# Hybrid block with bidirectional SSD, Fourier and gated mixing, convolutional FFN

A Trainium2 kernel in Tile, and a series of changes to it. Each change is traced through the code, then its result is given.

The kernel normalises and modulates a 1024 by 1024 activation, forms SSD, Fourier and gated-MLP branches from it, merges them through gates, and ends with a convolutional gated FFN and a final norm. The SSD runs over eight 128-token chunks in both directions, carrying a state per direction and adding intra-chunk products into `yacc`. Large products run on TensorE over float32r high and low parts, many of them as seven products on 2 by 2 blocks, accumulating in PSUM. ScalarE and VectorE evacuate PSUM, and intermediate gate blocks travel through DRAM tiles such as `Gd`. Tagged pools with a fixed number of slots hold the SBUF and PSUM tiles; the order comes from tracked reads and writes of each tile, with priorities and `issue_after` steering the schedule.

## The inputs

The reference program's inputs, by name, type and shape:

~~~text
x: float32 [1, 1024, 1024]
c: float32 [1, 1024]
ctx: float32 [1, 256, 1024]
c_ctx: float32 [1024]
w_mod: float32 [1, 1024, 6144]
b_mod: float32 [1, 6144]
norm1_w: float32 [1, 1024]
w_in: float32 [1, 1024, 7200]
ssd_conv_w: float32 [1, 5, 1536]
ssd_conv_b: float32 [1, 1536]
ssd_a_log: float32 [1, 2, 16]
ssd_dt_bias: float32 [1, 2, 16]
ssd_d: float32 [1, 16]
ssd_norm_w: float32 [1, 1024]
gmlp_w_s: float32 [1, 4, 128, 128]
gmlp_b_s: float32 [1, 4, 128]
w_ssd_o: float32 [1, 1024, 1024]
w_fft_o: float32 [1, 512, 1024]
w_gmlp_o: float32 [1, 512, 1024]
w_out: float32 [1, 1024, 1024]
norm2_w: float32 [1, 1024]
ffn_w_up: float32 [1, 1024, 5632]
ffn_conv_w: float32 [1, 3, 5632]
ffn_conv_b: float32 [1, 5632]
ffn_w_down: float32 [1, 2816, 1024]
final_norm_w: float32 [1024]
~~~

## The kernel

This version passes the check below. Parts that the changes do not touch are left out, as marked.

~~~python
import math
from contextlib import ExitStack, nullcontext
import concourse.bass as bass
import concourse.tile as tile
from concourse import mybir
from concourse._compat import with_exitstack
F32 = mybir.dt.float32
F32R = mybir.dt.float32r
AF = mybir.ActivationFunctionType
ALU = mybir.AluOpType
AX = mybir.AxisListType
P = 128
D = 1024
KT = D // P
L = 1024
LC = 256
NH = 16
NCH = L // P
D_FF = 2816
NFF = D_FF // P
EPS = 1e-6
NE, NO = 258, 256
GELU_C = 2.0 * math.sqrt(2.0 / math.pi)
T_XBC, T_Z, T_F, T_U, T_V, T_G = 0, 12, 20, 24, 28, 32
PRE, CRIT, CHAIN = 250, 200, 700
FF_CHUNKS = (6, 6, 4, 4, 2)
@with_exitstack
def hybrid_block_kernel(ctx: ExitStack, tc: tile.TileContext, a, dbg=None):
    nc = tc.nc
    V, S, G, PE, SY = nc.vector, nc.scalar, nc.gpsimd, nc.tensor, nc.sync
    def pool(name, bufs=1, **kw):
        return tc.alloc_tile_pool(name=name, bufs=bufs, **kw)
    const = pool("const")
    wpool = pool("wpool", bufs=6)
    mpool = pool("mpool", bufs=2)
    hpool = pool("hpool", bufs=16)
    tpool = pool("tpool", bufs=2, side="right")
    pss = pool("pss", bufs=1, space=bass.MemoryType.PSUM)
    psm = pool("psm", bufs=2, space=bass.MemoryType.PSUM)
    dram = pool("dram", space=bass.MemoryType.DRAM)
    def ps_big(name):
        return psm.tile([P, 1024], F32, tag="mm", name=name)
    def ps_small(name, tag="c"):
        return pss.tile([P, 512], F32, tag=tag, name=name)
    def load(shape, src, name, p=None):
        t = (p or const).tile(shape, F32, name=name, tag=name)
        SY.dma_start(t, src)
        return t
    def bc(ap, shape):
        return ap.broadcast_to(shape)
    cvec = load([P, KT, 2], a["cvec"], "cvec")
# ... lines 52 to 58 left out
    xT = [mpool.tile([P, 4, L], F32, tag="m", name=f"xT{i}") for i in range(2)]
# ... lines 60 to 62 left out
    def load_mod(k):
        r = []
        for i in range(2):
            wm = hpool.tile([P, 4, 256], F32, tag="h", name=f"wm{k}{i}")
            SY.dma_start(wm, a["wmod0"][k, :, 4 * i:4 * i + 4, :])
            r.append(wm)
        wm0.append(r)
# ... lines 70 to 72 left out
    ctxT = [tpool.tile([P, 4, LC], F32, tag="acc", name=f"ctxT{i}") for i in range(2)]
# ... lines 74 to 76 left out
    def wload(t):
        wraw[t] = wpool.tile([P, D], F32, tag="w", name=f"wx{t}r")
        SY.dma_start(wraw[t].rearrange("p (k c) -> p k c", k=KT), a["win"][T_XBC + t])
    wload(8)
    load_mod(1)
    wdr = ctxp.tile([P, KT, 32], F32, tag="tmp", name="wdr", bufs=2)
# ... lines 83 to 89 left out
    dtb = const.tile([P, 32], F32, name="dtb")
    SY.dma_start(dtb, a["dtbias"].partition_broadcast(P))
    aneg = const.tile([P, 32], F32, name="aneg")
# ... lines 93 to 95 left out
    expo = const.tile([P, 16], F32, name="expo")
    V.memset(expo, -0.5)
    sc_ = const.tile([P, KT, 2], F32, name="silc")
# ... lines 99 to 101 left out
    csp = const.tile([P, KT, 4], F32R, name="csp")
    S.activation(csp[:, :, 0:2], sc_, AF.Copy)
    V.tensor_tensor(csp[:, :, 2:4], sc_, csp.bitcast(F32)[:, :, 0:2], op=ALU.subtract)
    sel = const.tile([4, 2], F32, name="sel")
    V.tensor_tensor(sel, ident[0:4, 0:2], ident[0:4, 2:4], op=ALU.add)
    def late_consts():
        r = [load(sh, a[n], n) for sh, n in (([P, KT], "n2w"), ([P, KT], "nfw"), ([P, KT], "ssdd"), ([P, KT], "ssdn"),
                                             ([P, 44, 3], "fconvw"), ([P, 44], "fconvb"))]
        return r
    def wsplit(src, shape, name, lo_eng=None, raw=None):
# ... lines 112 to 114 left out
        r = wpool.tile([P, n], F32, tag="w", name=name + "r") if raw is None else raw
        h = wpool.tile([P, n], F32R, tag="w", name=name + "h")
        l = wpool.tile([P, n], F32R, tag="w", name=name + "l")
# ... lines 118 to 123 left out
    def win(t, name):
        with tc.high_priority(offset=PRE):
            return wsplit(a["win"][t], [P, KT, P], name)
# ... lines 127 to 137 left out
    def f32(t):
        return t.bitcast(F32)
    def halves(ps):
        return [(ps[:, 0:512], slice(0, 512)), (ps[:, 512:1024], slice(512, 1024))]
    def split(src, hi, lo, lo_eng=None):
        S.activation(hi, src, AF.Copy)
        return (lo_eng or G).tensor_tensor(lo, src, hi.bitcast(F32), op=ALU.subtract)
    last_op = {}
    def rstd_bcast(ss, n, dim, out, diag, tags, name, scale=1.0):
        v_ = const.tile([P, 16], F32, tag="rs_v", name="rv" + name, bufs=2)
        V.tensor_scalar(v_[:, 0:n], ss, scale / dim, EPS, op0=ALU.mult, op1=ALU.add)
        r_ = const.tile([P, 16], F32, tag="rs_r", name="rr" + name, bufs=2)
# ... lines 150 to 161 left out
    def tok_sums(ps, src, n, c0=0):
        for t in range(n):
            PE.matmul(ps[:, c0 + t:c0 + t + 1], src[:, t * P:(t + 1) * P], ones[:, 0:1], start=True, stop=True)
    psx = ps_small("psx", "c")
    qx = [tpool.tile([P, L], F32, tag=("tmp", "zz")[i], name=f"qx{i}", bufs=1) for i in range(2)]
    for k in range(KT):
# ... lines 168 to 171 left out
        q = s2.tile([P, L], F32, tag="CT", name=f"sqx{k}")
# ... lines 173 to 177 left out
    rbx = tpool.tile([P, L], F32, tag="tmp", name="rbx", bufs=1)
    dgx = tpool.tile([P, L], F32, tag="zz", name="dgx", bufs=1)
    with tc.high_priority(offset=CHAIN):
        rstd_bcast(ssx, NCH, float(D), rbx, dgx, ("y", "c2"), "x")
    hch = ctxp.tile([P, KT, LC], F32R, name="hch")
    hcl = ctxp.tile([P, KT, LC], F32R, name="hcl")
    pssc = ps_small("pssc", "c")
    qc = [[s2.tile([P, 2, LC], F32, tag=f"st{j}", name=f"qc{i}{j}") for j in range(2)] for i in range(2)]
# ... lines 186 to 195 left out
    rbc = ctxp.tile([P, LC], F32, tag="acc", name="rbc", bufs=2)
    dgc = ctxp.tile([P, LC], F32, tag="tmp", name="dgc", bufs=2)
    rstd_bcast(ssc, 2, float(D), rbc, dgc, ("y",), "c")
    psmod = ps_small("psmod", "t")
    mods = const.tile([P, KT, 2, 2], F32, name="mods")
    crow = [p_[0:4, 256:512] for p_ in (psmod, ps_small("psrow", "c"))]
    mrt = s2.tile([4, 2, 256], F32, tag="CT", name="mrow")
    mrow = [mrt[:, i, :] for i in range(2)]
    def mod_rows(k):
        for i in range(2):
            wm = wm0[k][i]
            wh = s2.tile([P, 4, 256], F32R, tag="BT", name=f"wmh{k}{i}")
            wl = s2.tile([P, 4, 256], F32R, tag="Bt", name=f"wml{k}{i}")
# ... lines 209 to 216 left out
    Hr = [dram.tile([P, L], F32, name=f"Hr{k}") for k in range(KT)]
# ... lines 218 to 220 left out
    for k in range(KT):
# ... lines 222 to 231 left out
        hh[k] = hpool.tile([P, L], F32R, tag="h", name=f"hh{k}")
        hl[k] = hpool.tile([P, L], F32R, tag="h", name=f"hl{k}")
# ... lines 234 to 253 left out
    hc = lambda k: (hch[:, k, :], hcl[:, k, :])
    def conv5(ps, n, t, acc):
        S.activation(acc, ps, AF.Identity, bias=cb_[:, t:t + 1], scale=cw[:, t, 2:3])
        for j in (1, 3, 0, 4):
            o = j - 2
            lo, hi = max(0, -o), min(n, n - o)
            V.scalar_tensor_tensor(acc[:, lo:hi], ps[:, lo + o:hi + o], cw[:, t, j:j + 1], acc[:, lo:hi],
                                   op0=ALU.mult, op1=ALU.add)
    def silu_half(dst, acc, tmp):
        S.activation(tmp, acc, AF.Tanh)
        V.scalar_tensor_tensor(dst, tmp, 1.0, acc, op0=ALU.add, op1=ALU.mult)
    def dt_chain(src, n, pl, nm, keep):
# ... lines 266 to 270 left out
        tl = lambda q: pl.tile(sh, F32, name=q + nm, tag=q + nm)
# ... lines 272 to 286 left out
        dt = keep.tile(sh, F32, name="dt" + nm, tag="dt" + nm)
# ... lines 288 to 296 left out
        cum = keep.tile(sh, F32, name="ncum" + nm, tag="ncum" + nm)
        wd = keep.tile(sh, F32, name="wd" + nm, tag="wd" + nm)
        et = keep.tile(sh, F32, name="et" + nm, tag="et" + nm)
# ... lines 300 to 308 left out
    Std = dram.tile([2, 2, P, 512], F32, name="Std")
    wdt = ctxp.tile([P, KT, 64], F32R, name="wdt")
    S.activation(wdt[:, :, 0:32], wdr, AF.Copy)
    G.tensor_tensor(wdt[:, :, 32:64], wdr, f32(wdt)[:, :, 0:32], op=ALU.subtract)
    def dt_mm(outs, xs):
        for k in range(KT):
            for q in range(2):
                for o, sl in outs:
                    PE.matmul(o, wdt[:, k, :], xs(k)[q][:, sl], start=k + q == 0, stop=k + q == KT)
    def ctx_dt():
        ps = ps_small("psdc", "y")
        dt_mm([(ps[0:64, 0:LC], slice(0, LC))], hc)
        s_ = ctxp.tile([64, LC], F32, tag="acc", name="dtc_s", bufs=2)
        S.activation(s_, ps[0:64, 0:LC], AF.Copy)
        _, _, wd, et, _ = dt_chain(s_, 2, ctxp, "c", ctxp)
        return wd, et
    def latent_dt():
        ps = [ps_small(f"psdl{q}", ("c", "c2")[q]) for q in range(2)]
        dt_mm([(ps[q][0:64, :], slice(512 * q, 512 * q + 512)) for q in range(2)], hx)
        s_ = tpool.tile([64, L], F32, tag="tmp", name="dt_s", bufs=1)
        for q in range(2):
            S.activation(s_[:, 512 * q:512 * q + 512], ps[q][0:64, :], AF.Copy)
        return dt_chain(s_, NCH, ddp, "l", sp)
    cm = []
    def ctx_post(t, ps):
        Xc, Bc = cm[0:2]
        acc_ = ctxp.tile([P, LC], F32, tag="acc", name=f"cacc{t}", bufs=2)
        tmp_ = ctxp.tile([P, LC], F32, tag="tmp", name=f"ctmp{t}", bufs=2)
# ... lines 337 to 344 left out
    def ctx_tile(t, wt=None):
        wt = wt or win(T_XBC + t, f"wc{t}")
        ps = ps_small(f"psc{t}", ("y", "c")[t % 2])
        mm3([(ps[:, 0:LC], slice(0, LC))], wt, hc, KT)
        ctx_post(t, ps)
# ... lines 350 to 366 left out
    Xd = [dram.tile([NCH, P, 512], F32, name=f"Xd{g}") for g in range(2)]
    Ud = [dram.tile([P, L], F32, name=f"Ud{g}") for g in range(4)]
    Fd = [dram.tile([P, L], F32, name=f"Fd{g}") for g in range(4)]
    yacc, scr = {}, {}
    def xbc_mm(t, ctx_too=False):
# ... lines 372 to 374 left out
        else:
            with tc.issue_after(last_op["hh"].ins):
                wt = win(T_XBC + t, f"wx{t}")
        ps = ps_big(f"psx{t}")
        mm3(halves(ps), wt, hx, KT)
        if not ctx_too:
            return ps, None
        pc = ps_small(f"psc{t}", "y")
        mm3([(pc[:, 0:LC], slice(0, LC))], wt, hc, KT)
        return ps, pc
    def xbc_post(t, ps, dst):
        ac = tpool.tile([P, L], F32, tag="acc", name=f"acc{t}")
        conv5(ps, L, t, ac)
        tm = tpool.tile([P, L], F32, tag="tmp", name=f"tmp{t}", bufs=1)
        silu_half(ac if dst is None else dst, ac, tm)
        return ac
    def tok_major(src, nm, dst, tags=("t", "t")):
        for i in range(2):
            p_ = ps_small(f"pst{nm}{i}", tags[i])
            for c in range(4):
                PE.transpose(out=p_[:, c * P:(c + 1) * P], in_=src[:, (4 * i + c) * P:(4 * i + c + 1) * P],
                             identity=ident)
            S.activation(dst[:, 4 * i:4 * i + 4, :], p_.rearrange("p (c x) -> p c x", c=4), AF.Copy)
    def f_tile(g):
        wt = win(T_F + g, f"wf{g}")
        ps = ps_big(f"psf{g}")
        mm3(halves(ps), wt, hx, KT)
        f_ = tpool.tile([P, L], F32, tag="tmp", name=f"fs{g}", bufs=1)
        S.activation(f_, ps, AF.Copy)
        SY.dma_start(Fd[g], f_)
    def bc_tiles(g):
        return (s2.tile([P, L], F32, tag="BT", name=f"BT{g}"), s2.tile([P, NCH, P], F32, tag="Bt", name=f"Bt{g}"),
                s2.tile([P, L], F32, tag="CT", name=f"CT{g}"))
    def x_tile(g, i, ctx_too=False):
# ... lines 409 to 415 left out
        xt_ = tpool.tile([P, NCH, P], F32, tag="tmp", name=f"xt{t}", bufs=1)
        tok_major(ac, f"x{t}", xt_, ("t", "c2" if ctx_too else "t"))
        SY.dma_start(Xd[g].rearrange("c p x -> p c x")[:, :, i * P:(i + 1) * P], xt_)
    def group_in(g, fill=()):
        fill = list(fill)
        def filler():
            if fill:
                fill.pop(0)()
        BT, Bt, CT = bc_tiles(g)
        xbc_post(8 + g, xbc_mm(8 + g)[0], BT)
        tok_major(BT, f"b{g}", Bt)
        filler()
        xbc_post(10 + g, xbc_mm(10 + g)[0], CT)
        filler()
        yacc[g] = mpool.tile([P, 4, L], F32, tag="m", name=f"yacc{g}")
        for i in range(4):
            x_tile(g, i)
            filler()
        return BT, Bt, CT
    def rload(c, d_, g, hg, nm, tag):
        r = s3.tile([P, 4, P], F32, tag=tag, name=f"{nm}{g}{c}{hg}")
        o = d_ * 16 + g * 8 + hg * 4
        SY.dma_start(r, Rd[c, o:o + 4, :].partition_broadcast(P))
        return r
    def decay_rows(c, d_, g):
        r = s3.tile([P, 4, P], F32, tag="ro", name=f"ro{d_}{g}{c}")
# ... lines 442 to 447 left out
    def y_view(g, c):
        return yacc[g][:, :, c * P:(c + 1) * P]
    def y_off(g, c, d_, st, CT, eng):
        ro = decay_rows(c, d_, g)
        po = ps_small(f"po{d_}{g}{c}", ("c", "c2")[d_])
        for i in range(4):
            PE.matmul(po[:, i * P:(i + 1) * P], st[:, i * P:(i + 1) * P], CT[:, c * P:(c + 1) * P],
                      start=True, stop=True)
        t = scr[d_, g][:, 0:512].rearrange("p (i q) -> p i q", i=4)
        V.tensor_tensor(t, po.rearrange("p (i q) -> p i q", i=4), ro, op=ALU.mult)
        yv = y_view(g, c)
        eng.tensor_tensor(yv, yv, t, op=ALU.add)
    def state_step(st, X, c, d_, g, Bt):
        o = d_ * 16 + g * 8
        xw = scr[d_, g][:, 512:1024].rearrange("p (h q) -> p h q", h=8)
        G.tensor_tensor(xw, X.rearrange("p (h q) -> p h q", h=8),
                        bc(wdl[:, c, o:o + 8].unsqueeze(2), [P, 8, 64]), op=ALU.mult)
        p_ = ps_small(f"pS{d_}{g}{c}", ("c", "c2")[d_])
        PE.matmul(p_, Bt[:, c, :], xw.rearrange("p h q -> p (h q)"), start=True, stop=True)
        ns = s2.tile([P, 512], F32, tag=f"st{d_}", name=f"st{d_}{g}{c}")
        G.tensor_tensor(ns.rearrange("p (h q) -> p h q", h=8), st.rearrange("p (h q) -> p h q", h=8),
                        bc(etl[:, c, o:o + 8].unsqueeze(2), [P, 8, 64]), op=ALU.mult)
        last_op["state"] = V.tensor_tensor(ns, ns, p_, op=ALU.add)
        return ns
    def xload(g, c, nm):
        X = s3.tile([P, 512], F32, tag="X" + nm, name=f"X{nm}{g}{c}", bufs=2 if nm == "f" else 1)
        SY.dma_start(X, Xd[g][c])
        return X
    def ssd_group(g, BT, Bt, CT):
        st0 = []
        for d_ in range(2):
            st0.append(s2.tile([P, 512], F32, tag=f"st{d_}", name=f"st{d_}{g}i"))
            SY.dma_start(st0[d_], Std[d_, g])
        stf, stb = st0
        scr[0, g] = tpool.tile([P, L], F32, tag="zz", name=f"scr0{g}", bufs=1)
        scr[1, g] = s3.tile([P, L], F32, tag="scr", name=f"scr1{g}", bufs=1)
        cbr = s3.tile([P, NCH, P], F32, tag="cbr", name=f"cbr{g}", bufs=1)
        pcb = ps_big(f"pcb{g}")
        for c in range(NCH):
            PE.matmul(pcb[:, c * P:(c + 1) * P], BT[:, c * P:(c + 1) * P], CT[:, c * P:(c + 1) * P],
                      start=True, stop=True)
        S.activation(cbr, pcb.rearrange("p (c q) -> p c q", c=NCH), AF.Copy)
        for c in range(NCH):
            X = xload(g, c, "f")
            cbm = s3.tile([P, 2, P], F32, tag="cbm", name=f"cbm{g}{c}", bufs=1)
            V.tensor_tensor(cbm, bc(cbr[:, c, :].unsqueeze(1), [P, 2, P]), msk, op=ALU.mult)
            y_off(g, c, 0, stf, CT, G)
            if c < NCH - 1:
                stf = state_step(stf, X, c, 0, g, Bt)
            py = ps_small(f"py{g}{c}", "y")
            for hg in range(2):
                E = rload(c, 0, g, hg, "rf", "rf")
                rs = rload(c, 1, g, hg, "rs", "rs")
                Gm = s3.tile([P, 4, P], F32, tag="G", name=f"G{g}{c}{hg}")
                for h in range(4):
                    f = g * 8 + hg * 4 + h
                    S.activation(E[:, h, :], E[:, h, :], AF.Identity, bias=ncum[:, c, f:f + 1])
                    V.scalar_tensor_tensor(E[:, h, :], rs[:, h, :], ncum[:, c, 16 + f:17 + f], E[:, h, :],
                                           op0=ALU.add, op1=ALU.min)
                    S.activation(Gm[:, h, :], cbm[:, 0, :], AF.Copy, scale=dtl[:, c, f:f + 1])
                S.activation(E, E, AF.Exp)
                for h in range(4):
                    f = g * 8 + hg * 4 + 16 + h
                    S.activation(rs[:, h, :], cbm[:, 1, :], AF.Copy, scale=dtl[:, c, f:f + 1])
                V.tensor_tensor(Gm, Gm, rs, op=ALU.add)
                V.tensor_tensor(E, E, Gm, op=ALU.mult)
                for h in range(4):
                    hd = (4 * hg + h) * 64
                    j = h % 2
                    i = 2 * hg + h // 2
                    PE.matmul(py[64 * j:64 * j + 64, i * P:(i + 1) * P], X[:, hd:hd + 64], E[:, h, :],
                              start=True, stop=True)
            yv = y_view(g, c)
            V.tensor_tensor(yv, py.rearrange("p (i q) -> p i q", i=4), yv, op=ALU.add)
            cb = NCH - 1 - c
            y_off(g, cb, 1, stb, CT, V)
            if cb > 0:
                Xb = xload(g, cb, "b")
                stb = state_step(stb, Xb, cb, 1, g, Bt)
# ... lines 527 to 531 left out
    cmt = mpool.tile([P, 4, L], F32, tag="m", name="ctxm")
# ... lines 533 to 540 left out
    Rd = dram.tile([NCH, 32, P], F32, name="Rd")
# ... lines 542 to 545 left out
    Rs_ = ddp.tile([P, 2, P], F32, tag="ul", name="Rs_")
    S.activation(Rs_, psr[:, 0:2 * P].rearrange("p (i q) -> p i q", i=2), AF.Copy)
    SY.dma_start(Rd.rearrange("(i c) h q -> (c h) i q", i=2), Rs_)
    yacc[0] = mpool.tile([P, 4, L], F32, tag="m", name="yacc0")
# ... lines 550 to 558 left out
    ddp.release()
    s3 = pool("s3", bufs=2, side="right")
    ssd_group(0, *gi)
    with tc.issue_after(last_op["state"].ins):
        V.tensor_scalar(ssdn, ssdn, 0.5, None, op0=ALU.mult)
    gi = group_in(1, [lambda g=g: f_tile(g) for g in range(4)])
    ssd_group(1, *gi)
    s3.release()
    Sg = [[dram.tile([P, L], F32, name=f"Sg{b}{d}") for d in range(8)] for b in range(3)]
    Gm = [dram.tile([P, L], F32, name=f"Gm{g}") for g in range(4)]
    Uf = [dram.tile([P, NE + NO], F32, name=f"Uf{i}") for i in range(5)]
    psq = [ps_small("psq0", "t"), None]
    def gelu(ps, dst, nm):
        x2 = tpool.tile([P, L], F32, tag="acc", name="x2" + nm)
        S.activation(x2, ps, AF.Square)
        G.tensor_scalar(x2, x2, 0.044715, 1.0, op0=ALU.mult, op1=ALU.add)
        V.tensor_tensor(x2, x2, ps, op=ALU.mult)
        S.activation(x2, x2, AF.Tanh, scale=0.5 * GELU_C)
        V.scalar_tensor_tensor(dst, x2, 1.0, ps, op0=ALU.add, op1=ALU.mult)
    def u_tile(g):
        wt = win(T_U + g, f"wu{g}")
        ps = ps_big(f"psu{g}")
        mm3(halves(ps), wt, hx, KT)
        u_ = tpool.tile([P, L], F32, tag="tmp", name=f"us{g}", bufs=1)
        gelu(ps, u_, f"u{g}")
        SY.dma_start(Ud[g], u_)
    def z_tile(g, i, qz):
# ... lines 586 to 589 left out
        th = tpool.tile([P, L], F32, tag="acc", name=f"th{t}")
# ... lines 591 to 597 left out
        q = tpool.tile([P, L], F32, tag="tmp", name=f"yq{t}", bufs=1)
# ... lines 599 to 602 left out
    def y_norm(g, tags):
        rb = tpool.tile([P, L], F32, tag="zz", name=f"rby{g}", bufs=1)
        dg = tpool.tile([P, L], F32, tag="tmp", name=f"dgy{g}", bufs=1)
# ... lines 606 to 609 left out
    qz = s2.tile([P, L], F32, tag="BT", name="qz0")
# ... lines 611 to 618 left out
    NEO = NE + NO
    gp = pool("gp", bufs=2, side="right")
    fp = pool("fp", side="right")
    tabc = fp.tile([P, P], F32, name="tabc")
    SY.dma_start(tabc, a["tabc"])
    fT = []
    for g in range(4):
        f_ = fp.tile([P, L], F32, name=f"fT{g}", tag="fT", bufs=2)
# ... lines 627 to 629 left out
    for cs in range(2):
        tb = fp.tile([P, 4, NEO], F32, name=f"tab{cs}", tag="tab", bufs=2)
        SY.dma_start(tb, a["tabl"][cs].rearrange("l p k -> p l k"))
        tabs.append(tb)
    tp = fp.tile([P, 4, 2, 4, 64], F32, name="tp")
    tm_ = fp.tile([P, 4, 2, 4, 64], F32, name="tm")
    for g in range(4):
# ... lines 637 to 640 left out
        c1 = fp.tile([P, 512], F32, name=f"c1{g}", tag="c1", bufs=2)
# ... lines 642 to 648 left out
    for u in (0, 1, 4, 2, 3):
        M = P if u < 4 else 4
        cs = 1 if u in (2, 3) else 0
        uh = fp.tile([P, NEO], F32, name=f"uh{u}", tag="uh", bufs=2)
# ... lines 653 to 660 left out
    def v_front(g, tag="zz"):
        wsT = gp.tile([P, P], F32, name=f"wsT{g}", tag="wsT")
        SY.dma_start(wsT, a["wsT"][g])
        bsb = gp.tile([P, P], F32, name=f"bsb{g}", tag="bsb")
# ... lines 665 to 668 left out
        with tc.high_priority(offset=CRIT):
            if tag == "acc":
                v_ = tpool.tile([P, L], F32, tag=tag, name=f"vT{g}")
            else:
                v_ = tpool.tile([P, L], F32, tag=tag, name=f"vT{g}", bufs=1)
            gelu(ps, v_, f"v{g}")
        return g, v_, wsT, bsb
    def v_back(g, v_, wsT, bsb):
        vt = tpool.tile([P, NCH, P], F32, tag="tmp", name=f"vt{g}", bufs=1)
        with tc.high_priority(offset=CRIT):
            tok_major(v_, f"v{g}", vt)
            u_ = tpool.tile([P, L], F32, name=f"uT{g}", tag="acc")
# ... lines 681 to 694 left out
    qz = tpool.tile([P, L], F32, tag="zz", name="qz1", bufs=1)
# ... lines 696 to 700 left out
    HB = 512
    HS = (slice(0, HB), slice(HB, L))
    ORDER = (1, 6, 5, 7, 2, 3, 4)
# ... lines 704 to 708 left out
    def ps4(name):
        return psb.tile([P, HB], F32, tag="m", name=name)
    bt_n = [0]
    def bt_pair(nm, in_x=None):
        i = bt_n[0] % 14
        bt_n[0] += 1
        p_, th_, tl_ = (xp, "x", "x") if (i < 6 if in_x is None else in_x) else (hpool, "h", "h")
        return (p_.tile([P, 2, HB], F32R, tag=th_, name="bh" + nm), p_.tile([P, 2, HB], F32R, tag=tl_, name="bl" + nm))
    def b_tiles(kh, nm, order=ORDER, in_x=None):
        B = {p: [] for p in ORDER}
        T = []
# ... lines 720 to 724 left out
        if order is not ORDER:
            T = {p: T[2 * i:2 * i + 2] for i, p in enumerate(order)}
        return B, T
    def build(src, kh, nm, e1=None, e2=None):
        B, T = b_tiles(kh, nm)
        np_ = kh // 2
        e1, e2 = e1 or V, e2 or V
        def put(p, kp, ap, eng):
            h, l = T[ORDER.index(p) * np_ + kp]
            split(ap, h, l, eng)
        def tt(tag, x, y, op, kp, n_):
            t = tpool.tile([P, 2, HB], F32, tag=tag, name=f"T{n_}{nm}{kp}", bufs=1)
            V.tensor_tensor(t, x, y, op=op)
            return t
# ... lines 739 to 756 left out
    def weight_tools(src0, src1, kh, nm, on_v=()):
        n = kh * P
        def raw(q, r, half):
            t = wx.tile([P, n], F32, tag="rw", name=f"A{q}{nm}", bufs=5)
            SY.dma_start(t.rearrange("p (k c) -> p k c", c=P), (src0, src1)[r][:, kh * half:kh * half + kh, :])
            return t
        def s_(q, x, y, op, t=None):
            t = t if t is not None else wx.tile([P, n], F32, tag="ws", name=f"S{q}{nm}", bufs=3)
            V.tensor_tensor(t, x, y, op=op)
            return t
        def put(p, ap):
            t = wpool.tile([P, 2, n], F32R, tag="w", name=f"w{p}{nm}")
            S.activation(t[:, 0, :], ap, AF.Copy)
            (V if p in on_v else G).tensor_tensor(t[:, 1, :], ap, f32(t)[:, 0, :], op=ALU.subtract)
            return t.rearrange("p q (k c) -> p q k c", c=P)
# ... lines 772 to 779 left out
    def seven_weights(src0, src1, kh, nm, on_v):
# ... lines 781 to 795 left out
        return w
    def keep(dst, ps):
        with tc.high_priority(offset=CRIT):
            S.activation(dst, ps, AF.Copy)
    def unit_add(o, x, y):
        with tc.high_priority(offset=CRIT):
            return V.tensor_tensor(o, x, y, op=ALU.add)
    def unit_steps(src0, src1, kh, B, consume, nm, side=None, on_v=()):
        w = seven_weights(src0, src1, kh, nm, on_v)
        def add(o, x, y):
            ins = unit_add(o, x, y)
            if side is not None:
                with tc.issue_after(ins.ins):
                    next(side, None)
        Y = ps4("Y" + nm)
        p1 = s1p.tile([P, HB], F32, tag="p1", name="p1" + nm)
# ... lines 812 to 814 left out
        U = tpool.tile([P, L], F32, tag="acc", name="U" + nm)
        u2, u3 = U[:, HS[0]], U[:, HS[1]]
        X = ps4("X" + nm)
        Z = ps_small("z" + nm, ("c", "c2")[un[0] % 2])
# ... lines 819 to 838 left out
    def sum_steps(src0, src1, kh, B, consume, nm, on_v=()):
        w = seven_weights(src0, src1, kh, nm, on_v)
        def out(r, h, ps):
            with tc.high_priority(offset=CRIT):
                consume(r, h, ps)
        Y = ps4("Y" + nm)
# ... lines 845 to 847 left out
        X = ps4("X" + nm)
        Z = ps_small("z" + nm, ("c", "c2")[un[0] % 2])
# ... lines 850 to 864 left out
    def run_units(units):
        units = iter(units)
        cur = next(units)
        next(cur)
        while cur is not None:
            next(cur)
            nxt = next(units, None)
            if nxt is not None:
                next(nxt)
            next(cur)
            cur = nxt
    def last_two(args, first, on_v=()):
        st = []
        for src0, src1, kh, B, consume, nm in args:
# ... lines 879 to 885 left out
            Z = ps_small("z" + nm, ("c", "c2")[un[0] % 2])
            un[0] += 1
            Y = ps4("Y" + nm)
            p1 = s1p.tile([P, HB], F32, tag="p1", name="p1" + nm)
            U = tpool.tile([P, L], F32, tag="acc", name="U" + nm)
            u2, u3 = U[:, HS[0]], U[:, HS[1]]
            prod(Z, w5, B[5], kh, True)
            if 1 in first:
                prod(Y, w[1], B[1], kh, True)
                keep(p1, Y)
                W = ps4("W" + nm)
# ... lines 897 to 905 left out
        for (src0, src1, kh, B, consume, nm), (Z, Y, p1, u2, u3) in zip(args, st):
# ... lines 907 to 918 left out
            X = ps4("X" + nm)
            if 1 in first:
# ... lines 921 to 928 left out
                Y = ps4("V" + nm)
# ... lines 930 to 949 left out
        def bank(i):
            return ps_small(f"e{i}{nm}", tags[i]) if tags[i] else ps4(f"e{i}{nm}")
        raw, s_, put = weight_tools(src0, src1, kh, nm)
        def block(o, w0, b0, w1, b1, r, h):
            prod(o, w0, B[b0], kh, True)
            prod(o, w1, B[b1], kh, False)
            consume(r, h, o, None)
# ... lines 957 to 967 left out
    def sum_by_halves(src0, src1, kh, B, consume, nm, on_v=()):
        raw, s_, put = weight_tools(src0, src1, kh, nm, on_v)
        def out(r, h, ps):
            with tc.high_priority(offset=CRIT):
                consume(r, h, ps)
# ... lines 973 to 981 left out
        X, Y = ps4("X" + nm), ps4("Y" + nm)
# ... lines 983 to 1002 left out
        Z = ps_small("z" + nm, ("c", "c2")[un[0] % 2])
# ... lines 1004 to 1011 left out
    xt = [(xp.tile([P, 2, HB], F32R, tag="x", name=f"tx{i}"), xp.tile([P, 2, HB], F32R, tag="x", name=f"ty{i}"))
# ... lines 1013 to 1020 left out
    for k in range(4):
        def blk(q, kk, h):
            t = wx.tile([P, HB], F32, tag="rw", name=f"Hb{q}{k}", bufs=5)
            SY.dma_start(t, Hr[kk][:, HS[h]])
            return t
        def diff(q, x, y, o=None):
            o = o if o is not None else wx.tile([P, HB], F32, tag="ws", name=f"H{q}{k}", bufs=3)
            V.tensor_tensor(o, x, y, op=ALU.subtract)
            return o
# ... lines 1030 to 1037 left out
        t4 = diff(4, b21, t2, s1p.tile([P, HB], F32, tag="p1", name=f"H4{k}") if k < 2 else b21)
        with tc.issue_after(last_op["z"].ins):
            split(t4, *Bh[4][k], V)
    def gate_unit(b, d, md):
        def consume(r, h, src, spare):
            S.activation(spare, src, AF.Sigmoid)
            SY.dma_start(Sg[b][d + 4 * r][:, HS[h]], spare)
        args = (a["win"][T_G + 8 * b + d], a["win"][T_G + 8 * b + d + 4], 4, Bh, consume, f"g{b}{d}")
        return unit_steps(*args, md) if (b, d) < (2, 2) else args
    def load_gates(b, d):
        r = []
        for q in range(2):
            t = tpool.tile([P, L], F32, tag=("tmp", "zz")[q], name=f"sg{b}{d}{q}", bufs=1)
# ... lines 1051 to 1053 left out
    mod2 = const.tile([P, 2, 4, KT], F32, name="mod2")
    def modulation():
        cr = tpool.tile([P, D], F32, tag="zz", name="crow", bufs=1)
        SY.dma_start(cr, a["crow"].partition_broadcast(P))
        ct = tpool.tile([P, D], F32, tag="tmp", name="ctanh", bufs=1)
# ... lines 1059 to 1064 left out
        def fetch(n):
            if n < len(todo):
                b, k, i = todo[n]
                SY.dma_start(wm[n % 4], a["wmod1"][b, k, :, HS[i]])
# ... lines 1069 to 1084 left out
    g1 = const.tile([P, KT], F32, name="g1")
    g2 = const.tile([P, KT], F32, name="g2")
    sh2 = const.tile([P, KT], F32, name="sh2")
    A2 = const.tile([P, KT], F32, name="A2")
# ... lines 1089 to 1094 left out
    def grid(ts):
        return lambda q, kp, h: ts[q][:, 2 * kp:2 * kp + 2, HS[h]]
    By = build(grid(yacc), 4, "y")
    mt = [mpool.tile([P, 4, L], F32, tag="m", name=f"mt{i}") for i in range(2)]
    def mview(d, hs=slice(0, L)):
        return mt[d // 4][:, d % 4, hs]
    def ssd_unit(d):
        sg = []
        def consume(r, h, src, spare):
            if not sg:
                sg.extend(load_gates(0, d))
            V.tensor_tensor(mview(d + 4 * r, HS[h]), src, sg[r][:, HS[h]], op=ALU.mult)
        return unit_steps(a["wso"][d], a["wso"][d + 4], 4, By, consume, f"p0{d}")
    run_units(ssd_unit(d) for d in range(4))
    def wpair(src, nm, raw=None):
        if raw is None:
            raw = wx.tile([P, HB], F32, tag="rw", name=f"r{nm}", bufs=5)
            SY.dma_start(raw.rearrange("p (k c) -> p k c", c=P), src)
        t = wpool.tile([P, 2, HB], F32R, tag="w", name=f"p{nm}")
# ... lines 1114 to 1117 left out
    def upack(nm, tag):
        ta = xp.tile([P, 3, NE], F32R, tag=tag, name=f"Ua{nm}")
        tb = xp.tile([P, 2 * NE + NO], F32R, tag=tag, name=f"Ub{nm}")
        t_ = xp.tile([P, 4, NO], F32R, tag=tag, name=f"Uc{nm}")
# ... lines 1122 to 1125 left out
    for u in range(5):
        M = P if u < 4 else 4
        r_ = hpool.tile([P, NEO], F32, tag=("h", "h")[u % 2], name=f"Ur{u}")
# ... lines 1129 to 1131 left out
    w64 = hpool.tile([4, D], F32, name="w64", tag="h")
    SY.dma_start(w64, a["w64"])
    w64h = xp.tile([4, D], F32R, name="w64h", tag="x")
    w64l = xp.tile([4, D], F32R, name="w64l", tag="x")
    split(w64, w64h, w64l, V)
    PAIRS = (0, 4, 1, 5, 2, 6, 3, 7)
    for d in PAIRS:
        sg = tpool.tile([P, L], F32, tag="acc", name=f"sf{d}")
        SY.dma_start(sg, Sg[1][d])
        with tc.high_priority(offset=PRE):
            wr = wx.tile([P, 2, 2, P], F32, tag="rw", name=f"wfo{d}", bufs=5)
            SY.dma_start(wr, a["wfo"][d])
            we = wx.tile([P, 2, 2, P], F32, tag="ws", name=f"wfs{d}", bufs=3)
# ... lines 1145 to 1157 left out
        bs = xp.tile([P, NEO], F32, tag="x", name=f"bs{d}")
        S.activation(bs[:, 0:NE], pb[0][:, 0:NE], AF.Copy)
        S.activation(bs[:, NE:NEO], pb[1][:, 0:NO], AF.Copy)
        zz = xp.tile([P, L], F32, tag="x", name=f"zz{d}")
# ... lines 1162 to 1168 left out
    for g in range(4):
        t = tpool.tile([P, L], F32, tag=("tmp", "zz")[g % 2], name=f"gm{g}", bufs=1)
        SY.dma_start(t, Gm[g])
        gh.append(hpool.tile([P, L], F32R, tag="h", name=f"gh{g}"))
        gl.append(hpool.tile([P, L], F32R, tag="h", name=f"gl{g}"))
        split(t, gh[g], gl[g], V)
    mh, ml = {}, {}
    for i, d in enumerate(PAIRS):
        sg = tpool.tile([P, L], F32, tag=("tmp", "zz")[i % 2], name=f"sg2{d}", bufs=1)
# ... lines 1178 to 1186 left out
        mh[d] = p_.tile([P, L], F32R, tag=th_, name=f"mh{d}")
        ml[d] = p_.tile([P, L], F32R, tag=tl_, name=f"ml{d}")
        split(mview(d), mh[d], ml[d], V)
    xl = [mpool.tile([P, 4, L], F32, tag="m", name=f"xl{i}") for i in range(2)]
    Xs = [dram.tile([P, L], F32, name=f"Xs{d}") for d in range(8)]
    def xlv(d, hs=slice(0, L), t=None):
        return (t or xl)[d // 4][:, d % 4, hs]
    for d in range(8):
# ... lines 1195 to 1206 left out
    def part_norm(qs, n, nm, tags, rb, dg):
# ... lines 1208 to 1211 left out
        ss = const.tile([P, NCH], F32, name=f"ss{nm}", tag="ssy", bufs=2)
# ... lines 1213 to 1215 left out
    def put2(p, kp, ap, eng):
        h, l = T2[p][kp]
        split(ap, h, l, eng)
    def pr(q, kp, h):
        return xl[q][:, 2 * kp:2 * kp + 2, HS[h]]
    def tt(tag, x, y, nm):
        t = tpool.tile([P, 2, HB], F32, tag=tag, name=nm, **({} if tag == "acc" else {"bufs": 1}))
        order.append(V.tensor_tensor(t, x, y, op=ALU.subtract))
        return t
    order = []
    def h2_norm(ks, hf, rb):
        for k in ks:
            xv = xlv(k, HS[hf])
            V.scalar_tensor_tensor(xv, xv, A2[:, k:k + 1], rb, op0=ALU.mult, op1=ALU.mult)
            S.activation(xv, xv, AF.Identity, bias=sh2[:, k:k + 1])
    def h2_first(hf):
        hs = HS[hf]
        qa = tpool.tile([P, 2, HB], F32, tag="tmp", name=f"qn{hf}", bufs=1)
        for d in range(8):
# ... lines 1235 to 1239 left out
            qs = add_sq(qa, xlv(d, hs), d, hf, ps, g1[:, d:d + 1], "n",
                        lambda n_: tpool.tile([P, HB], F32, tag="acc", name=n_), (7,), (V, V))
            SY.dma_start(Xs[d][:, hs], xlv(d, hs))
        rb = tpool.tile([P, HB], F32, tag="zz", name=f"rbn{hf}", bufs=1) if hf == 0 else None
        dg = tpool.tile([P, HB], F32, tag="acc", name=f"dgn{hf}")
        with tc.high_priority(offset=CHAIN):
            ps = part_norm([qa[:, 0], qa[:, 1]] + qs, HB, f"n{hf}", ("t", "y"), rb if hf == 0 else None, dg)
        return rb if hf == 0 else ps
    rb2 = h2_first(0)
    for q in range(2):
        for kp in range(2):
            h2_norm((4 * q + 2 * kp, 4 * q + 2 * kp + 1), 0, rb2)
            put2(1 + q, kp, pr(q, kp, 0), V)
    rb2 = h2_first(1)
    def h2_half():
        for q, p in ((1, 3), (0, 4)):
            for kp in range(2):
                h2_norm((4 * q + 2 * kp, 4 * q + 2 * kp + 1), 1, rb2)
                put2(p, kp, pr(q, kp, 1), V)
    def h2_rest():
        t2 = []
        for kp in range(2):
            t1 = tt(("tmp", "zz")[kp], pr(0, kp, 1), pr(0, kp, 0), f"hT1{kp}")
            t2.append(tt("acc", pr(1, kp, 1), t1, f"hT2{kp}"))
            put2(5, kp, t1, G)
            put2(6, kp, t2[kp], V)
        for kp in range(2):
            t3 = tt(("tmp", "zz")[kp], pr(1, kp, 1), pr(0, kp, 1), f"hT3{kp}")
            put2(7, kp, t3, G)
            V.tensor_tensor(t2[kp], pr(1, kp, 0), t2[kp], op=ALU.subtract)
            put2(4, kp, t2[kp], V)
    def conv3(ps, t, ac):
        S.activation(ac, ps, AF.Identity, bias=fcb[:, t:t + 1], scale=fcw[:, t, 1:2])
        p3, a3 = ps.rearrange("p (r w) -> p r w", w=64), ac.rearrange("p (r w) -> p r w", w=64)
        V.scalar_tensor_tensor(a3[:, :, 1:64], p3[:, :, 0:63], fcw[:, t, 0:1], a3[:, :, 1:64],
                               op0=ALU.mult, op1=ALU.add)
        V.scalar_tensor_tensor(a3[:, :, 0:63], p3[:, :, 1:64], fcw[:, t, 2:3], a3[:, :, 0:63],
                               op0=ALU.mult, op1=ALU.add)
    Gd = [dram.tile([P, 8, HB], F32, name=f"Gd{i}") for i in range(NFF // 2)]
    gts, aas, met = {}, {}, set()
    def up_unit(j):
        def consume(r, h, src, spare):
            q, gt = j % 2, gts[j // 2]
            if r == 1:
                conv3(src, NFF + j, gt[:, 2 * q + h, :])
            else:
                if j < 2:
                    aas[j, h] = s1p.tile([P, HB], F32, tag="p1", name=f"aa{j}{h}")
                elif h == 0:
                    aa = tpool.tile([P, L], F32, tag="tmp", name=f"aa{j}", bufs=1)
                    aas[j, 0], aas[j, 1] = aa[:, HS[0]], aa[:, HS[1]]
                conv3(src, j, aas[j, h])
                S.activation(aas[j, h], aas[j, h], AF.Silu)
            if (j, h) in met:
                V.tensor_tensor(gt[:, 2 * q + h, :], gt[:, 2 * q + h, :], aas[j, h], op=ALU.mult)
            met.add((j, h))
        args = (a["wup"][j], a["wup"][NFF + j], 4, B2, consume, f"up{j}")
        if j >= NFF - 2:
            return args
        return plain_steps(*args, ((None,) * 4, (None, "c2", "t", "y"))[j]) if j < 2 else unit_steps(*args, on_v=(2, 3))
    def gate_tile(jp):
        gts[jp] = mpool.tile([P, 8, HB], F32, tag="m", name=f"gt{jp}")
# ... lines 1302 to 1307 left out
    h2_half()
    next(pre[0])
    next(pre[1])
    next(pre[1])
    h2_rest()
    un[0] += un[0] % 2
    def gate_sums(jp):
        gt = gts[jp]
        if jp == NFF // 2 - 1:
            SY.dma_start(Gd[jp][:, 0:4, :], gt[:, 0:4, :])
            return
        V.tensor_tensor(gt[:, 4, :], gt[:, 1, :], gt[:, 0, :], op=ALU.subtract)
        V.tensor_tensor(gt[:, 5, :], gt[:, 3, :], gt[:, 4, :], op=ALU.subtract)
        V.tensor_tensor(gt[:, 6, :], gt[:, 3, :], gt[:, 1, :], op=ALU.subtract)
        V.tensor_tensor(gt[:, 7, :], gt[:, 2, :], gt[:, 5, :], op=ALU.subtract)
        SY.dma_start(Gd[jp][:, 0, :], gt[:, 0, :])
        SY.dma_start(Gd[jp][:, 2:8, :], gt[:, 2:8, :])
    gate_sums(0)
    def up_stage():
        for j in range(2, NFF - 2):
            if j % 2 == 0:
                gate_tile(j // 2)
            yield up_unit(j)
    def with_sums(units):
        for j, u in enumerate(units, 2):
            def steps(j=j, u=u):
                for n_, _ in enumerate(u):
                    if n_ == 2 and j % 2:
                        gate_sums(j // 2)
                    yield
            yield steps()
    run_units(with_sums(up_stage()))
    gate_tile(NFF // 2 - 1)
    for _ in last_two([up_unit(j) for j in (NFF - 2, NFF - 1)], (1, 5, 7), on_v=(2, 3)):
        pass
    gate_sums(NFF // 2 - 1)
    WHERE = {1: 0, 6: 5, 5: 4, 7: 6, 2: 2, 3: 3, 4: 7}
    j0 = 0
    for ci, kc in enumerate(FF_CHUNKS[:-1]):
        kh = kc // 2
        B = {p: [] for p in ORDER}
        seq = [(p, k) for p in ORDER for k in range(kh)]
        for i in range(0, len(seq), 2):
            m = min(2, len(seq) - i)
            r = xp.tile([P, 2, HB], F32, tag="x", name=f"gr{ci}{i}")
            for q in range(m):
                p, k = seq[i + q]
                SY.dma_start(r[:, q, :], Gd[j0 // 2 + k][:, WHERE[p], :])
            p_, th_, tl_ = (xp, "x", "x") if i < 8 and ci < 3 else (hpool, "h", "h")
            h_ = p_.tile([P, 2, HB], F32R, tag=th_, name=f"gh{ci}{i}")
            l_ = p_.tile([P, 2, HB], F32R, tag=tl_, name=f"gl{ci}{i}")
            for q in range(m):
                B[seq[i + q][0]].append((h_[:, q, :], l_[:, q, :]))
            split(r[:, 0:m, :], h_[:, 0:m, :], l_[:, 0:m, :], G if i % 6 == 4 else V)
        if ci == 0:
            xf = [mpool.tile([P, 4, L], F32, tag="m", name=f"xf{i}") for i in range(2)]
            for d in (0, 4, 1, 5, 2, 6, 3, 7):
                SY.dma_start(xlv(d, t=xf), Xs[d])
        def down_unit(d, halves):
            def consume(r, h, src):
                dd = d + 4 * r
                xv = xlv(dd, HS[h], xf)
                V.scalar_tensor_tensor(xv, src, g2[:, dd:dd + 1], xv, op0=ALU.mult, op1=ALU.add)
            args = (a["wdn"][d, :, j0:j0 + kc, :], a["wdn"][d + 4, :, j0:j0 + kc, :], kh, B, consume, f"d{ci}{d}")
            return (sum_by_halves if halves else sum_steps)(*args, on_v=(3, 4))
        if ci < len(FF_CHUNKS) - 2:
            run_units(down_unit(d, False) for d in range(4))
        else:
            tail = [down_unit(d, True) for d in range(4)]
        j0 += kc
    def hl_tile(src, shape, nm, eng):
        r = xp.tile(shape, F32, tag="x", name="r" + nm)
        SY.dma_start(r, src)
        h = xp.tile(shape, F32R, tag="x", name="h" + nm)
        l = xp.tile(shape, F32R, tag="x", name="l" + nm)
        split(r, h, l, eng)
        return h, l
# ... lines 1385 to 1387 left out
    SEG = (slice(0, 512), slice(512, 768), slice(768, 1024))
    sums, rbf = {}, {}
    def last_products(i):
        hs = SEG[i]
        n = hs.stop - hs.start
        qa = xp.tile([P, 2, n], F32, tag="x", name=f"qf{i}")
        qs = []
        for d in range(8):
# ... lines 1396 to 1398 left out
            qs += add_sq(qa, xlv(d, hs, xf), d, i, ps, g2[:, d:d + 1], "f",
                         lambda n_: xp.tile([P, n], F32, tag="x", name=n_), ((7,), (6, 7), (4, 5, 6, 7))[i],
                         ((G, V), (G, G), (V, V))[i])
        sums[i] = [qa[:, 0], qa[:, 1]] + qs
    def last_norm(i):
        n = SEG[i].stop - SEG[i].start
        rb = xp.tile([P, n], F32, tag="x", name=f"rbf{i}")
        dg = xp.tile([P, n], F32, tag="x", name=f"dgf{i}")
        with tc.high_priority(offset=CHAIN):
            rbf[i] = (rb, part_norm(sums[i], n, f"f{i}", ("t", ("y", "c", "c2")[i]), None, dg))
# ... lines 1409 to 1423 left out
    def staggered(n):
        for i in range(n + len(tail) - 1):
            for q in range(n):
                if 0 <= i - q < len(tail):
                    next(tail[i - q])
# ... lines 1429 to 1453 left out
def _blocks(w, k):
    n = w.shape[1] // P
    return w.reshape(k, P, n, P).transpose(2, 1, 0, 3)
def _cols(v):
    return v.reshape(-1, P).T
def _tables():
# ... lines 1460 to 1471 left out
    i = np.arange(P)
    cst = np.stack([np.eye(P), np.ones((P, P)), i[:, None] <= i[None, :], i[:, None] >= i[None, :]], axis=1)
    f = np.float32
    return tabc.astype(f), tabl.astype(f), cst.astype(f)
def prepare(i):
    import numpy as np
    i = {k: np.asarray(v) for k, v in i.items()}
    w_in = i["w_in"][0]
    tabc, tabl, cst = _tables()
    r = {}
    r["cvec"] = np.stack([i["c"][0].reshape(KT, P).T, i["c_ctx"].reshape(KT, P).T], axis=2)
    r["ctxT"] = i["ctx"][0].T.reshape(KT, P, LC)
    r["xT"] = i["x"][0].T.reshape(KT, P, L)
    r["consts"] = cst
    r["tabc"], r["tabl"] = tabc, tabl
    wm = i["w_mod"][0]
    r["wmod0"] = wm[:, 0:2048].reshape(KT, P, 2, KT, P).transpose(3, 1, 0, 2, 4).reshape(KT, P, KT, 2 * P)
    r["wmod1"] = wm[:, 2048:].reshape(D, 4, KT, P).transpose(1, 2, 3, 0)
    r["crow"] = i["c"][0]
    r["bmod"] = _cols(i["b_mod"][0])
    r["n1w"], r["n2w"], r["nfw"] = (_cols(v) for v in (i["norm1_w"][0], i["norm2_w"][0], i["final_norm_w"]))
    r["convw"] = i["ssd_conv_w"][0].reshape(5, 12, P).transpose(2, 1, 0)
    r["convb"] = _cols(i["ssd_conv_b"][0])
    r["ssdd"] = _cols(np.repeat(i["ssd_d"][0], 64))
    r["ssdn"] = _cols(i["ssd_norm_w"][0])
    r["fconvw"] = i["ffn_conv_w"][0].reshape(3, 44, P).transpose(2, 1, 0)
    r["fconvb"] = _cols(i["ffn_conv_b"][0])
    r["dtbias"] = i["ssd_dt_bias"][0].reshape(32)
    r["alog"] = i["ssd_a_log"][0].reshape(32)
    r["win"] = np.concatenate([_blocks(w_in[:, 0:1536], KT), _blocks(w_in[:, 1568:], KT)], axis=0)
    r["wdt"] = w_in[:, 1536:1568].reshape(KT, P, 32).transpose(1, 0, 2)
    r["wso"] = _blocks(i["w_ssd_o"][0], KT)
# ... lines 1504 to 1520 left out
def kernel(**inputs):
# ... lines 1522 to 1525 left out
    for name, v in prepare(inputs).items():
        arrays[f"in_{name}_dram"] = v
        aps[name] = nc.dram_tensor(f"in_{name}_dram", v.shape, mybir.dt.from_np(v.dtype), kind="ExternalInput").ap()
    aps["out"] = nc.dram_tensor("out_0_dram", (KT, P, L), F32, kind="ExternalOutput").ap()
# ... lines 1530 to 1534 left out
~~~

## The check

Each version is built for the chip and then run in the instruction-level simulator with its race detector on. The run must end, and the outputs must be finite and agree with the reference within bounds. A version can fail by a data race (a PSUM bank conflict among them), a semaphore race, a deadlock, NaN or inf, wrong values, a read of memory that it has not written, or a refusal by the build. The simulator fills memory that was never written with NaN and refuses most reads of bytes that still belong to an earlier tile. Tile gives a tile its slot at its first write; tiles of one tag take their slots in the order in which the code first writes them, while other ready work may be reordered; a deadlock over slots is found when the kernel is built.

## Change 1, to the kernel above

~~~diff
--- before.py
+++ after.py
@@ -24,6 +24,7 @@
 T_XBC, T_Z, T_F, T_U, T_V, T_G = 0, 12, 20, 24, 28, 32
 PRE, CRIT, CHAIN = 250, 200, 700
 FF_CHUNKS = (6, 6, 4, 4, 2)
+PARTS = (0, 1, 2, 6, 7, 8, 9)
 @with_exitstack
 def hybrid_block_kernel(ctx: ExitStack, tc: tile.TileContext, a, dbg=None):
     nc = tc.nc
@@ -1276,6 +1277,7 @@
         V.scalar_tensor_tensor(a3[:, :, 0:63], p3[:, :, 1:64], fcw[:, t, 2:3], a3[:, :, 0:63],
                                op0=ALU.mult, op1=ALU.add)
     Gd = [dram.tile([P, 8, HB], F32, name=f"Gd{i}") for i in range(NFF // 2)]
+    Gl = {i: dram.tile([P, 8, HB], F32, name=f"Gl{i}") for i in PARTS}
     gts, aas, met = {}, {}, set()
     def up_unit(j):
         def consume(r, h, src, spare):
@@ -1320,8 +1322,19 @@
         V.tensor_tensor(gt[:, 5, :], gt[:, 3, :], gt[:, 4, :], op=ALU.subtract)
         V.tensor_tensor(gt[:, 6, :], gt[:, 3, :], gt[:, 1, :], op=ALU.subtract)
         V.tensor_tensor(gt[:, 7, :], gt[:, 2, :], gt[:, 5, :], op=ALU.subtract)
+        if jp in PARTS:
+            return
         SY.dma_start(Gd[jp][:, 0, :], gt[:, 0, :])
         SY.dma_start(Gd[jp][:, 2:8, :], gt[:, 2:8, :])
+    def gate_parts(jp):
+        gt = gts[jp]
+        for s0, n in ((0, 1), (2, 2), (4, 2), (6, 2)):
+            sl = slice(s0, s0 + n)
+            h_ = tpool.tile([P, 2, HB], F32R, tag="acc", name=f"gp{jp}{s0}")
+            S.activation(h_[:, 0:n, :], gt[:, sl, :], AF.Copy)
+            V.tensor_tensor(gt.bitcast(F32R)[:, sl, :], gt[:, sl, :], f32(h_)[:, 0:n, :], op=ALU.subtract)
+            SY.dma_start(Gd[jp][:, sl, :], f32(h_)[:, 0:n, :])
+            SY.dma_start(Gl[jp][:, sl, :], gt[:, sl, :])
     gate_sums(0)
     def up_stage():
         for j in range(2, NFF - 2):
@@ -1334,6 +1347,8 @@
                 for n_, _ in enumerate(u):
                     if n_ == 2 and j % 2:
                         gate_sums(j // 2)
+                    if n_ == 2 and j % 2 == 0 and j // 2 - 1 in PARTS:
+                        gate_parts(j // 2 - 1)
                     yield
             yield steps()
     run_units(with_sums(up_stage()))
@@ -1349,16 +1364,22 @@
         seq = [(p, k) for p in ORDER for k in range(kh)]
         for i in range(0, len(seq), 2):
             m = min(2, len(seq) - i)
-            r = xp.tile([P, 2, HB], F32, tag="x", name=f"gr{ci}{i}")
-            for q in range(m):
-                p, k = seq[i + q]
-                SY.dma_start(r[:, q, :], Gd[j0 // 2 + k][:, WHERE[p], :])
+            parts = j0 // 2 in PARTS
+            r = None if parts else xp.tile([P, 2, HB], F32, tag="x", name=f"gr{ci}{i}")
             p_, th_, tl_ = (xp, "x", "x") if i < 8 and ci < 3 else (hpool, "h", "h")
             h_ = p_.tile([P, 2, HB], F32R, tag=th_, name=f"gh{ci}{i}")
             l_ = p_.tile([P, 2, HB], F32R, tag=tl_, name=f"gl{ci}{i}")
             for q in range(m):
-                B[seq[i + q][0]].append((h_[:, q, :], l_[:, q, :]))
-            split(r[:, 0:m, :], h_[:, 0:m, :], l_[:, 0:m, :], G if i % 6 == 4 else V)
+                p, k = seq[i + q]
+                B[p].append((h_[:, q, :], l_[:, q, :]))
+                jk, w = j0 // 2 + k, WHERE[p]
+                if parts:
+                    SY.dma_start(f32(h_)[:, q, :], Gd[jk][:, w, :])
+                    SY.dma_start(f32(l_)[:, q, :], Gl[jk][:, w, :])
+                else:
+                    SY.dma_start(r[:, q, :], Gd[jk][:, w, :])
+            if not parts:
+                split(r[:, 0:m, :], h_[:, 0:m, :], l_[:, 0:m, :], G if i % 6 == 4 else V)
         if ci == 0:
             xf = [mpool.tile([P, 4, L], F32, tag="m", name=f"xf{i}") for i in range(2)]
             for d in (0, 4, 1, 5, 2, 6, 3, 7):
~~~

The change stores the gate blocks listed in `PARTS` as high and low parts in `Gd` and `Gl`, through `gate_parts` called from `with_sums`, and the down stage loads them directly. Two things are to be checked: whether each `gts` tile keeps its slot until its `gate_parts` is done, and whether every slice of `Gd` and `Gl` that the down stage loads has been written.

`mpool` has two slots of tag `"m"`. `gate_parts(jp)` runs at the third step of unit `j = 2 * jp + 2`, when `gts[jp]` and `gts[jp + 1]` are the live pair. `gate_tile(jp + 2)` is reached later, when unit `2 * jp + 4` is fetched or, for `jp` = 8, after `run_units`, and a slot is released after all readers of its tile. `gate_sums(jp)` ran at the third step of unit `2 * jp + 1`, or directly as `gate_sums(0)` for index 0, so slices 4 to 7 are filled. Each tile keeps its slot until its parts are stored.

`up_stage` yields `range(2, NFF - 2)`, which is 2 to 19 with `NFF` = 22. The even `j` are 2 to 18, so `gate_parts` is called only for `jp` up to 8, where listed. Index 9 is also in `PARTS`: `gate_sums(9)`, at `j` = 19, returns before its two stores, and a call of `gate_parts(9)` would need `j` = 20. Nothing writes `Gd[9]` or `Gl[9]`.

The fourth chunk has `j0` = 16 and `kh` = 2, so `parts` is true for index 8 and `jk` takes 8 and 9. The pair with `q` = 1, `w` = 0 loads `Gd[9][:, 0, :]`, which is still the NaN fill.

Verdict: it produces NaN or inf.

Result: the version produced NaN or inf.

~~~text
NonfiniteError: Gd9_9464 has 65536 nan elements, 100%
~~~

## Change 2, to the kernel above

~~~diff
--- before.py
+++ after.py
@@ -24,6 +24,7 @@
 T_XBC, T_Z, T_F, T_U, T_V, T_G = 0, 12, 20, 24, 28, 32
 PRE, CRIT, CHAIN = 250, 200, 700
 FF_CHUNKS = (6, 6, 4, 4, 2)
+PARTS = (0, 1, 2, 6, 7, 8, 9)
 @with_exitstack
 def hybrid_block_kernel(ctx: ExitStack, tc: tile.TileContext, a, dbg=None):
     nc = tc.nc
@@ -1276,6 +1277,7 @@
         V.scalar_tensor_tensor(a3[:, :, 0:63], p3[:, :, 1:64], fcw[:, t, 2:3], a3[:, :, 0:63],
                                op0=ALU.mult, op1=ALU.add)
     Gd = [dram.tile([P, 8, HB], F32, name=f"Gd{i}") for i in range(NFF // 2)]
+    Gl = {i: dram.tile([P, 8, HB], F32, name=f"Gl{i}") for i in PARTS}
     gts, aas, met = {}, {}, set()
     def up_unit(j):
         def consume(r, h, src, spare):
@@ -1320,8 +1322,19 @@
         V.tensor_tensor(gt[:, 5, :], gt[:, 3, :], gt[:, 4, :], op=ALU.subtract)
         V.tensor_tensor(gt[:, 6, :], gt[:, 3, :], gt[:, 1, :], op=ALU.subtract)
         V.tensor_tensor(gt[:, 7, :], gt[:, 2, :], gt[:, 5, :], op=ALU.subtract)
+        if jp in PARTS:
+            return
         SY.dma_start(Gd[jp][:, 0, :], gt[:, 0, :])
         SY.dma_start(Gd[jp][:, 2:8, :], gt[:, 2:8, :])
+    def gate_parts(jp):
+        gt = gts[jp]
+        for s0, n in ((0, 1), (2, 2), (4, 2), (6, 2)):
+            sl = slice(s0, s0 + n)
+            h_ = tpool.tile([P, 2, HB], F32R, tag="acc", name=f"gp{jp}{s0}")
+            S.activation(h_[:, 0:n, :], gt[:, sl, :], AF.Copy)
+            V.tensor_tensor(gt.bitcast(F32R)[:, sl, :], gt[:, sl, :], f32(h_)[:, 0:n, :], op=ALU.subtract)
+            SY.dma_start(Gd[jp][:, sl, :], f32(h_)[:, 0:n, :])
+            SY.dma_start(Gl[jp][:, sl, :], gt[:, sl, :])
     gate_sums(0)
     def up_stage():
         for j in range(2, NFF - 2):
@@ -1337,6 +1350,8 @@
                     yield
             yield steps()
     run_units(with_sums(up_stage()))
+    if NFF // 2 - 2 in PARTS:
+        gate_parts(NFF // 2 - 2)
     gate_tile(NFF // 2 - 1)
     for _ in last_two([up_unit(j) for j in (NFF - 2, NFF - 1)], (1, 5, 7), on_v=(2, 3)):
         pass
@@ -1349,16 +1364,22 @@
         seq = [(p, k) for p in ORDER for k in range(kh)]
         for i in range(0, len(seq), 2):
             m = min(2, len(seq) - i)
-            r = xp.tile([P, 2, HB], F32, tag="x", name=f"gr{ci}{i}")
-            for q in range(m):
-                p, k = seq[i + q]
-                SY.dma_start(r[:, q, :], Gd[j0 // 2 + k][:, WHERE[p], :])
+            parts = j0 // 2 in PARTS
+            r = None if parts else xp.tile([P, 2, HB], F32, tag="x", name=f"gr{ci}{i}")
             p_, th_, tl_ = (xp, "x", "x") if i < 8 and ci < 3 else (hpool, "h", "h")
             h_ = p_.tile([P, 2, HB], F32R, tag=th_, name=f"gh{ci}{i}")
             l_ = p_.tile([P, 2, HB], F32R, tag=tl_, name=f"gl{ci}{i}")
             for q in range(m):
-                B[seq[i + q][0]].append((h_[:, q, :], l_[:, q, :]))
-            split(r[:, 0:m, :], h_[:, 0:m, :], l_[:, 0:m, :], G if i % 6 == 4 else V)
+                p, k = seq[i + q]
+                B[p].append((h_[:, q, :], l_[:, q, :]))
+                jk, w = j0 // 2 + k, WHERE[p]
+                if parts:
+                    SY.dma_start(f32(h_)[:, q, :], Gd[jk][:, w, :])
+                    SY.dma_start(f32(l_)[:, q, :], Gl[jk][:, w, :])
+                else:
+                    SY.dma_start(r[:, q, :], Gd[jk][:, w, :])
+            if not parts:
+                split(r[:, 0:m, :], h_[:, 0:m, :], l_[:, 0:m, :], G if i % 6 == 4 else V)
         if ci == 0:
             xf = [mpool.tile([P, 4, L], F32, tag="m", name=f"xf{i}") for i in range(2)]
             for d in (0, 4, 1, 5, 2, 6, 3, 7):
~~~

The change stores gate blocks as high and low parts in `Gd` and `Gl`, calls `gate_parts` after `run_units`, and loads the parts directly for chunks in `PARTS`. Two things are to be checked: whether every `Gd` and `Gl` slice that the down stage loads has been written, and whether the `gts` tile that `gate_parts` reads still owns its `mpool` slot there.

`gate_sums` now returns before its two `SY.dma_start` lines for every `jp` in `PARTS`, that is 0, 1, 2, 6, 7, 8 and 9. The remaining writer of those `Gd` blocks is `gate_parts`, which alone writes `Gl`. It has one call, after `run_units`, with `NFF // 2 - 2` = 9. The printed loop in `with_sums` calls only `gate_sums`. So `Gd` and `Gl` are written for index 9 and for none of 0, 1, 2, 6, 7 and 8.

The down stage starts with `ci` = 0, `j0` = 0 and `kh` = 3, and `0 in PARTS` makes `parts` true. Its first pair is `(1, 0)`, so `jk` = 0 and `w` = `WHERE[1]` = 0. `SY.dma_start(f32(h_)[:, q, :], Gd[jk][:, w, :])` therefore loads `Gd[0][:, 0, :]`, which holds only the NaN fill. The matching load from `Gl[0]` is equally unwritten.

`gts[9]` is sound: units 18 and 19 have filled it, `gate_sums(9)` has formed slices 4 to 7, and `gate_parts(9)` stands before `gate_tile(NFF // 2 - 1)`. With two slots of tag `"m"`, the tile keeps its slot for these reads. The break is the first load of chunk 0.

Verdict: it produces NaN or inf.

Result: the version produced NaN or inf.

~~~text
NonfiniteError: Gd0_9455 has 65536 nan elements, 100%
~~~

## Change 3, to the kernel above

~~~diff
--- before.py
+++ after.py
@@ -1322,6 +1322,12 @@
         V.tensor_tensor(gt[:, 7, :], gt[:, 2, :], gt[:, 5, :], op=ALU.subtract)
         SY.dma_start(Gd[jp][:, 0, :], gt[:, 0, :])
         SY.dma_start(Gd[jp][:, 2:8, :], gt[:, 2:8, :])
+    def gate_tile(jp):
+        gts[jp] = mpool.tile([P, 8, HB], F32, tag="m", name=f"gt{jp}")
+    gate_tile(0)
+    for u in pre:
+        for _ in u:
+            pass
     gate_sums(0)
     def up_stage():
         for j in range(2, NFF - 2):
@@ -1484,6 +1490,10 @@
     r["xT"] = i["x"][0].T.reshape(KT, P, L)
     r["consts"] = cst
     r["tabc"], r["tabl"] = tabc, tabl
+    ind = np.zeros((4, 32, 8, P), np.float32)
+    for h in range(8):
+        ind[:, [h, h + 8], h] = 1.0
+    r["ind"] = ind.reshape(P, L)
     wm = i["w_mod"][0]
     r["wmod0"] = wm[:, 0:2048].reshape(KT, P, 2, KT, P).transpose(3, 1, 0, 2, 4).reshape(KT, P, KT, 2 * P)
     r["wmod1"] = wm[:, 2048:].reshape(D, 4, KT, P).transpose(1, 2, 3, 0)
~~~

Before `gate_sums(0)` the change redefines `gate_tile`, calls `gate_tile(0)` and runs the generators in `pre` to their end; `prepare` also gains an array `ind`. Two things are to be checked: whether the steps of `pre` run there find their operands and slots still valid, and whether the tile bound to `gts[0]` holds all four gate blocks when `gate_sums(0)` reads it.

The kernel above prints every line from `next(pre[1])` to `gate_sums(0)`, and none of them advances `pre` again. There `gate_sums(0)` reads `gt[:, 0, :]` to `gt[:, 3, :]` of a `gts[0]` already bound, and that kernel is correct. So every `consume` of units 0 and 1 has run before the added loop, into that earlier tile through `gt = gts[j // 2]`. What is left in `pre` has no gate block to write.

The added `gate_tile(0)` then binds `gts[0]` to a new `mpool` tile. `gate_sums(0)` writes its slices 4 to 7 with VectorE but reads slices 0 to 3, which no instruction has written in this tile; the four products stay in the abandoned one.

`SY.dma_start(Gd[jp][:, 0, :], gt[:, 0, :])` thus has no writer of slice 0 to wait for, and the writes to slices 4 to 7 do not overlap it. Its bytes lie in a slot of tag `"m"`, which has served other tiles since `xT`. No semaphore orders the store behind writes by those owners, `xT` included, so it races with them. A chip would store foreign bytes too. The array `ind` is only an unread input.

Verdict: it fails with a data race.

Result: the version failed with a data race.

~~~text
RaceCondition: Single-core race (core 0)
READ(gt0_9797) without proper synchronization with prior op WRITE(xT0_97) which is Activation instruction #33, but this READ is only synchronized with Activation instructions through #0. The current op is SDMA packets on HWDGE queue of SP (qSPDynamicHW) engines 0,1,2,3,4,5,6,7,8,9,10,11,12,13,14,15 (#44 on engine 0).
Prior Instruction I-556 : ACT Activation out=[dt.float32@xT0_97_set:[[4096, 128], [1, 1024]]] in=[dt.float32@xT0_97_set:[[4096, 128], [1, 1024]], dt.float32@mods_249_set:[[32, 128], [1, 1]], 1, 0] func=ActivationFunctionType.Identity  update:S[Activation_49]++1
[cut]
~~~

## Change 4, to the kernel above

~~~diff
--- before.py
+++ after.py
@@ -481,19 +481,13 @@
         stf, stb = st0
         scr[0, g] = tpool.tile([P, L], F32, tag="zz", name=f"scr0{g}", bufs=1)
         scr[1, g] = s3.tile([P, L], F32, tag="scr", name=f"scr1{g}", bufs=1)
-        cbr = s3.tile([P, NCH, P], F32, tag="cbr", name=f"cbr{g}", bufs=1)
-        pcb = ps_big(f"pcb{g}")
-        for c in range(NCH):
-            PE.matmul(pcb[:, c * P:(c + 1) * P], BT[:, c * P:(c + 1) * P], CT[:, c * P:(c + 1) * P],
-                      start=True, stop=True)
-        S.activation(cbr, pcb.rearrange("p (c q) -> p c q", c=NCH), AF.Copy)
         for c in range(NCH):
             X = xload(g, c, "f")
+            pcb = ps_small(f"pcb{g}{c}", "c")
+            PE.matmul(pcb[:, 0:P], BT[:, c * P:(c + 1) * P], CT[:, c * P:(c + 1) * P], start=True, stop=True)
             cbm = s3.tile([P, 2, P], F32, tag="cbm", name=f"cbm{g}{c}", bufs=1)
-            V.tensor_tensor(cbm, bc(cbr[:, c, :].unsqueeze(1), [P, 2, P]), msk, op=ALU.mult)
+            V.tensor_tensor(cbm, bc(pcb[:, 0:P].unsqueeze(1), [P, 2, P]), msk, op=ALU.mult)
             y_off(g, c, 0, stf, CT, G)
-            if c < NCH - 1:
-                stf = state_step(stf, X, c, 0, g, Bt)
             py = ps_small(f"py{g}{c}", "y")
             for hg in range(2):
                 E = rload(c, 0, g, hg, "rf", "rf")
~~~

The change computes the `BT`–`CT` product per chunk in a `ps_small` tile `pcb` read directly by `cbm`, replacing `cbr`, and removes the forward `state_step` call. Two things are to be checked: whether `pcb` and the later `po` tile of tag `"c"` share their slot without loss or deadlock, and whether `stf` is the forward state entering chunk `c` at each `y_off`.

`pss` has one slot per tag, so `pcb` and the forward `po` alternate in tag `"c"`. For each chunk TensorE writes 128 columns of `pcb`, VectorE reads them into `cbm`, and the slot is free for `po`. `po` is emptied by the multiply with `ro` in `y_off`, and then the next `pcb` may be written. Neither tile waits for the other's later reader, and the backward direction uses `"c2"`. The `cbm` multiply has one PSUM input; the Trainium skill's page on PSUM allows VectorE at most one. This sharing holds.

`stf` is set by `stf, stb = st0`, the state loaded from `Std[0, g]`. The only line that advanced it was `stf = state_step(stf, X, c, 0, g, Bt)`, run for `c` = 0 to 6, and it is gone. `y_off(g, c, 0, stf, CT, G)` therefore reads the same initial state for all eight chunks.

Chunk 0 is right. For chunks 1 to 7 the decay by `etl` and the `Bt` and `xw` products of earlier chunks are missing, and `py` covers only pairs inside one chunk. `stb` still advances seven times. The forward carry never reaches `yacc`, so the output is wrong.

Verdict: it gives wrong values.

Result: the version gave wrong values.

~~~text
output 0 (1, 1024, 1024): relative error 1.098e-01 (under 2e-2 is asked for); farthest at (0, 256, 262): 7.699652194976807 for -27.268320083618164
~~~
